# A change to a kernel

A Trainium2 kernel in Tile. Each change is traced through the code before it is run; then its result is given, and at the end why.

## The inputs

From the reference program:

~~~python
D_MODEL = 1024
BATCH = 1
SEQ = 256
DEPTH = 2
HEAD_DIM = 64
A_HEADS = 8
A_WIDTH = A_HEADS * HEAD_DIM
B_WIDTH = 512
C_GROUPS = 4
C_WIDTH = 512
D_HEADS = 8
D_WIDTH = D_HEADS * HEAD_DIM
MOBA_BLOCK = 256
MOBA_TOPK = 3
MOBA_Q_CHUNK = 128
CONV_K = 31
SGU_CHUNK = 128
SB_Q_BLOCK = 128
D_FF = 2816
ROPE_THETA = 10000.0
RMS_EPS = 1e-6
LN_EPS = 1e-5
N_EVEN = (DEPTH + 1) // 2
N_ODD = DEPTH // 2
AB_IN = 3 * A_WIDTH + 2 * B_WIDTH
CD_IN = 2 * C_WIDTH + 3 * D_WIDTH
kernel_name = "hybrid_moba_conv_gmlp_stickbreak_trunk"
_first_inputs = setup_inputs
_narrow_inputs = setup_inputs
_drawn_inputs = setup_inputs
def setup_inputs(seed: int = 0) -> dict:
    key = jax.random.key(seed)
    ks = jax.random.split(key, 17)
    f32 = jnp.float32
    nrm = lambda k, shape, s: jax.random.normal(k, shape, f32) * s
    return {
        'x': jax.random.normal(ks[0], (BATCH, SEQ, D_MODEL), f32),
        'norm_g': 1.0 + nrm(ks[1], (DEPTH, 6, D_MODEL), 0.02),
        'ffn_w_gate': nrm(ks[2], (DEPTH, 2, D_MODEL, D_FF), D_MODEL ** -0.5),
        'ffn_w_up': nrm(ks[3], (DEPTH, 2, D_MODEL, D_FF), D_MODEL ** -0.5),
        'ffn_w_down': nrm(ks[4], (DEPTH, 2, D_FF, D_MODEL), D_FF ** -0.5),
        'ab_w_in': nrm(ks[5], (N_EVEN, D_MODEL, AB_IN), D_MODEL ** -0.5),
        'ab_w_out': nrm(ks[6], (N_EVEN, A_WIDTH + B_WIDTH, D_MODEL), (A_WIDTH + B_WIDTH) ** -0.5),
        'conv_w': nrm(ks[7], (N_EVEN, CONV_K, B_WIDTH), CONV_K ** -0.5),
        'conv_b': nrm(ks[8], (N_EVEN, B_WIDTH), 0.02),
        'conv_ln_g': 1.0 + nrm(ks[9], (N_EVEN, B_WIDTH), 0.02),
        'conv_ln_b': nrm(ks[10], (N_EVEN, B_WIDTH), 0.02),
        'cd_w_in': nrm(ks[11], (N_ODD, D_MODEL, CD_IN), D_MODEL ** -0.5),
        'cd_w_out': nrm(ks[12], (N_ODD, C_WIDTH + D_WIDTH, D_MODEL), (C_WIDTH + D_WIDTH) ** -0.5),
        'sgu_ln_g': 1.0 + nrm(ks[13], (N_ODD, C_WIDTH), 0.02),
        'sgu_ln_b': nrm(ks[14], (N_ODD, C_WIDTH), 0.02),
        'sgu_w': nrm(ks[15], (N_ODD, C_GROUPS, SGU_CHUNK, SGU_CHUNK), SGU_CHUNK ** -0.5),
        'sgu_b': 1.0 + nrm(ks[16], (N_ODD, C_GROUPS, SGU_CHUNK), 0.02),
    }
def setup_inputs(seed=0):
    import zlib
    import numpy as np
    out = dict(_first_inputs(seed))
    spreads = {}
    factors = {}
    for name, (base, spread) in spreads.items():
        noise = np.random.default_rng([zlib.crc32(name.encode()), seed]).standard_normal(out[name].shape)
        drawn = base * np.exp(spread * noise) if base else spread * noise
        out[name] = __import__('jax').numpy.asarray(drawn.astype(out[name].dtype))
    for name, factor in factors.items():
        out[name] = (out[name] * factor).astype(out[name].dtype)
    return out
def setup_inputs(seed=0):
    out = dict(_narrow_inputs(seed))
    wider = {'conv_ln_g': 3.53, 'conv_ln_b': 3.83, 'sgu_ln_g': 12.0, 'sgu_ln_b': 12.0, 'sgu_b': 9.97}
    for name, times in wider.items():
        mean = out[name].mean()
        out[name] = (mean + times * (out[name] - mean)).astype(out[name].dtype)
    return out
def setup_inputs(seed=0):
    import zlib
    import numpy as np
    out = dict(_drawn_inputs(seed))
    spreads = {}
    factors = {}
    for name, (base, spread) in spreads.items():
        noise = np.random.default_rng([zlib.crc32(name.encode()), seed]).standard_normal(out[name].shape)
        drawn = base * np.exp(spread * noise) if base else spread * noise
        out[name] = __import__('jax').numpy.asarray(drawn.astype(out[name].dtype))
    for name, factor in factors.items():
        out[name] = (out[name] * factor).astype(out[name].dtype)
    return out
~~~

## The kernel

This version passes the check below.

~~~python
import math
from contextlib import ExitStack
import numpy as np
import concourse.bass as bass
import concourse.tile as tile
from concourse import mybir
from concourse._compat import with_exitstack
F32 = mybir.dt.float32
F32R = mybir.dt.float32r
BF16 = mybir.dt.bfloat16
AF = mybir.ActivationFunctionType
ALU = mybir.AluOpType
AX = mybir.AxisListType
P = 128
D = 1024
KD = D // P
FF = 2816
FC = 256
NFC = FF // FC
NH = 8
HD = 64
CW = 512
TAPS = 31
PAD = TAPS - 1
NEG = -1e30
PRE_SCALE = 1.0 / 32.0
NW = 12
NRAW = 3
SIDE, EARLY = 13, 5
C_ID, C_ONES, C_MEAN, C_CAUSW, C_ROPE, C_MNEG, C_MSTRICT = 0, 128, 256, 384, 512, 768, 1024
C_KEEP, C_END = 768, 1280
def f32v(ap):
    return ap.bitcast(F32)
@with_exitstack
def trunk(ctx, tc, x, norm_g, w_gate, w_up, w_down, ab_in, ab_out, conv_w, conv_b, conv_g, conv_bb,
          cd_in, cd_out, sgu_g, sgu_b, sgu_w, sgu_bs, consts, out):
    nc = tc.nc
    cp = ctx.enter_context(tc.tile_pool(name="cp", bufs=1))
    wp = ctx.enter_context(tc.tile_pool(name="wp", bufs=1))
    sp = ctx.enter_context(tc.tile_pool(name="sp", bufs=1))
    pp = ctx.enter_context(tc.tile_pool(name="pp", bufs=1, space=bass.MemoryType.PSUM))
    def ps_acc(name, t):
        return pp.tile([P, 512], F32, tag=f"acc{t}", name=name, bufs=2)
    def ps_mm(name):
        return pp.tile([P, 512], F32, tag="mm", name=name, bufs=2)
    def ps_tr(name):
        return pp.tile([P, 512], F32, tag="tr", name=name, bufs=2)
    xs = [cp.tile([P, D], F32, name=f"x{t}") for t in range(2)]
    cst = cp.tile([P, C_KEEP], F32, name="cst")
    ident = cst[:, C_ID:C_ID + P]
    ones = cst[:, C_ONES:C_ONES + P]
    meanw = cst[:, C_MEAN:C_MEAN + P]
    causw = cst[:, C_CAUSW:C_CAUSW + P]
    mhalf = cp.tile([P, 1], F32, name="mhalf")
    nc.gpsimd.memset(mhalf, -0.5)
    early = cp.tile([P, 1], F32, name="early")
    nc.scalar.activation(early, mhalf, AF.Silu)
    def prep(loads, name):
        raw = wp.tile([P, 2048], F32, tag="raw", name=f"raw_{name}", bufs=NRAW)
        for dst, src in loads(raw):
            nc.sync.dma_start(dst, src)
        units = []
        for u in range(2):
            hi = wp.tile([P, 1024], F32R, tag="hi", name=f"hi{u}_{name}", bufs=NW)
            lo = wp.tile([P, 1024], F32R, tag="lo", name=f"lo{u}_{name}", bufs=NW)
            r = raw[:, u * 1024:(u + 1) * 1024]
            nc.scalar.activation(hi, r, AF.Copy)
            nc.vector.tensor_tensor(lo, r, f32v(hi), op=ALU.subtract)
            units.append((hi, lo))
        return units
    def prep_gu(l, j, c):
        units = []
        for half in range(2):
            def loads(raw):
                v = raw.rearrange("p (k g f) -> p k g f", k=4, g=2)
                rows = slice(half * 512, half * 512 + 512)
                cols = slice(c * FC, (c + 1) * FC)
                if (l, j, c, half) == (0, 0, 0, 0):
                    return [(v[:, k:k + 2, g, :], w[l, j, half * 512 + k * P:half * 512 + (k + 2) * P, cols].rearrange("(k p) f -> p k f", p=P))
                            for k in (0, 2) for g, w in ((0, w_gate), (1, w_up))]
                return [(v[:, :, g, :], w[l, j, rows, cols].rearrange("(k p) f -> p k f", p=P))
                        for g, w in ((0, w_gate), (1, w_up))]
            units += prep(loads, f"gu{l}{j}_{c}_{half}")
        return [(hi[:, o:o + 512], lo[:, o:o + 512]) for hi, lo in units for o in (0, 512)]
    def prep_in(w, c, name):
        units = []
        for half in range(2):
            def loads(raw):
                v = raw.rearrange("p (k f) -> p k f", k=4)
                return [(v, w[0, half * 512:half * 512 + 512, c * 512:(c + 1) * 512].rearrange("(k p) f -> p k f", p=P))]
            units += prep(loads, f"{name}_{c}_{half}")
        return [(hi[:, o:o + 512], lo[:, o:o + 512]) for hi, lo in units for o in (0, 512)]
    def prep_rows(w, r0, name):
        def loads(raw):
            v = raw.rearrange("p (k f) -> p k f", k=2)
            return [(v, w[r0:r0 + 256, :].rearrange("(k p) f -> p k f", p=P))]
        return prep(loads, name)
    def mm3(ps, xh, xl, wh, wl, first, last):
        nc.tensor.matmul(ps, xh, wh, start=first, stop=False)
        nc.tensor.matmul(ps, xh, wl, start=False, stop=False)
        nc.tensor.matmul(ps, xl, wh, start=False, stop=last)
    def transposes(src, name, n=4):
        ps = ps_tr(name)
        for i in range(n):
            nc.tensor.transpose(ps[:, i * P:(i + 1) * P], src[:, i * P:(i + 1) * P], ident)
        return ps
    def split(ps, hi, lo):
        nc.scalar.activation(hi, ps, AF.Copy)
        nc.vector.tensor_tensor(lo, ps, f32v(hi), op=ALU.subtract)
    def xT_tiles(t, name):
        hi = sp.tile([P, KD, P], F32R, tag=f"xh{t}", name=f"xh{t}_{name}")
        lo = sp.tile([P, KD, P], F32R, tag=f"xl{t}", name=f"xl{t}_{name}")
        return hi, lo
    def in_turn(dst, src):
        tc.keep_in_program_order(nc.sync.dma_start(dst, src))
    def row_of(row, n):
        return bass.AP(tensor=row.tensor, offset=row.offset, ap=[[0, P], [1, n]])
    def g_row(l, i):
        g = sp.tile([P, D], F32, tag="g", name=f"g{l}_{i}", bufs=2)
        in_turn(g, row_of(norm_g[l, i], D))
        return g
    def rstd_of(s, eps, name):
        v = sp.tile([P, 2], F32, tag="rv", name=f"v_{name}", bufs=4)
        nc.vector.tensor_scalar(v[:, 0:1], s[:, 0:1], s[:, 1:2], eps, op0=ALU.add, op1=ALU.add)
        nc.gpsimd.tensor_tensor(v[:, 1:2], v[:, 0:1], mhalf, op=ALU.pow)
        return v[:, 1:2]
    def pre_norm(t, g, name):
        s = sp.tile([P, 2], F32, tag="rs", name=f"s2_{name}{t}", bufs=4)
        hi, lo = xT_tiles(t, name)
        for j in range(2):
            c = slice(j * 512, (j + 1) * 512)
            y = sp.tile([P, 512], F32, tag="y", name=f"y{j}_{name}{t}", bufs=2)
            nc.vector.tensor_tensor(y, xs[t][:, c], g[:, c], op=ALU.mult)
            ps = transposes(y, f"xT{j}_{name}{t}")
            split(ps, hi[:, 4 * j:4 * j + 4].rearrange("p a b -> p (a b)"), lo[:, 4 * j:4 * j + 4].rearrange("p a b -> p (a b)"))
        for j in range(2):
            c = slice(j * 512, (j + 1) * 512)
            junk = sp.tile([P, 512], F32, tag="y", name=f"j2{j}_{name}{t}", bufs=2)
            nc.scalar.activation(junk, xs[t][:, c], AF.Square, scale=PRE_SCALE, accum_out=s[:, j:j + 1])
        return hi, lo, rstd_of(s, 1e-6, f"p{name}{t}")
    def post_norm(t, acc, g, half, name, last=False):
        sc = PRE_SCALE * (2.0 if half else 1.0)
        eps = 1e-6 * (4.0 if half else 1.0)
        s = sp.tile([P, 2], F32, tag="rs", name=f"s1_{name}{t}", bufs=4)
        tg = sp.tile([P, D], F32, tag="tg", name=f"tg_{name}{t}", bufs=1)
        for j in range(2):
            junk = sp.tile([P, 512], F32, tag="y", name=f"j1{j}_{name}{t}", bufs=2)
            nc.scalar.activation(junk, acc[j], AF.Square, scale=sc, accum_out=s[:, j:j + 1])
        r = rstd_of(s, eps, f"q{name}{t}")
        for j in range(2):
            nc.vector.tensor_tensor(tg[:, j * 512:(j + 1) * 512], acc[j], g[:, j * 512:(j + 1) * 512], op=ALU.mult)
        n = 4 if last else 2
        for j in range(n):
            c = slice(j * D // n, (j + 1) * D // n)
            nc.vector.scalar_tensor_tensor(xs[t][:, c], tg[:, c], r, xs[t][:, c], op0=ALU.mult, op1=ALU.add)
            if last:
                nc.sync.dma_start(out[0, t * P:(t + 1) * P, c], xs[t][:, c])
    def rows_product(t, acc, hi, lo, kts, units, first, last):
        for j in range(2):
            for i, kt in enumerate(kts):
                wh, wl = units[i]
                mm3(acc[j], hi[:, kt, :], lo[:, kt, :], wh[:, j * 512:(j + 1) * 512], wl[:, j * 512:(j + 1) * 512],
                    first and i == 0, last and i == len(kts) - 1)
    def ffn(l, j, pre, tail, hooks=()):
        gu_u, dn_u, hT, acc = {}, {}, {}, {}
        def GU(t, c):
            if c not in gu_u:
                gu_u[c] = prep_gu(l, j, c)
            hi, lo, r = pre[t]
            ps = ps_mm(f"gu{l}{j}_{t}_{c}")
            for k in range(KD):
                wh, wl = gu_u[c][k]
                mm3(ps, hi[:, k, :], lo[:, k, :], wh, wl, k == 0, k == KD - 1)
            sg = sp.tile([P, FC], F32, tag="p", name=f"sg{l}{j}_{t}_{c}", bufs=2)
            nc.scalar.activation(sg, ps[:, 0:FC], AF.Silu, scale=r)
            h = sp.tile([P, FC], F32, tag="pts", name=f"h{l}{j}_{t}_{c}", bufs=2)
            nc.vector.scalar_tensor_tensor(h, ps[:, FC:2 * FC], r, sg, op0=ALU.mult, op1=ALU.mult)
            hT[t, c] = h
        def T(t, c):
            h = hT[t, c]
            ps = transposes(h, f"hT{l}{j}_{t}_{c}", 2)
            d = sp.tile([P, 4, P], F32R, tag=("qT", "kT")[t], name=f"hs{l}{j}_{t}_{c}", bufs=2)
            hi, lo = d[:, 0:2, :], d[:, 2:4, :]
            split(ps[:, 0:FC], hi.rearrange("p a b -> p (a b)"), lo.rearrange("p a b -> p (a b)"))
            hT[t, c] = (hi, lo)
        def Dn(t, c):
            if c not in dn_u:
                dn_u[c] = prep_rows(w_down[l, j], c * FC, f"dn{l}{j}_{c}")
            if c == 0:
                acc[t] = [ps_acc(f"f{l}{j}_{t}_{i}", t) for i in range(2)]
            hi, lo = hT[t, c]
            rows_product(t, acc[t], hi, lo, (0, 1), dn_u[c], c == 0, c == NFC - 1)
            if c == NFC - 1:
                tail(t, acc[t])
        seq = [(GU, 0, 0)]
        for c in range(NFC):
            if c + 1 < NFC:
                seq.append((GU, 0, c + 1))
            seq.append((T, 0, c))
            if c > 0:
                seq.append((T, 1, c - 1))
            if c + 1 == NFC:
                seq.append((Dn, 0, c))
                seq.append((GU, 1, c))
                seq.append((Dn, 1, c - 1))
                seq.append((T, 1, c))
                seq.append((Dn, 1, c))
            else:
                seq.append((GU, 1, c))
                seq.append((Dn, 0, c))
                if c > 0:
                    seq.append((Dn, 1, c - 1))
        hooks = dict(hooks)
        for i, (f, t, c) in enumerate(seq):
            if i in hooks:
                hooks[i]()
            f(t, c)
    def in_proj(t, c, units, pre, name):
        hi, lo, _ = pre[t]
        ps = ps_mm(f"{name}_{t}_{c}")
        for k in range(KD):
            mm3(ps, hi[:, k, :], lo[:, k, :], units[k][0], units[k][1], k == 0, k == KD - 1)
        return ps
    def tok(name, bufs=4):
        return sp.tile([P, 512], F32, tag="tok", name=name, bufs=bufs)
    turns = [(0, 0), (0, 1), (1, 0), (1, 1)] + [(t, ci) for ci in (2, 3, 4) for t in range(2)]
    def even_mixer(pre, tail):
        nm = "ab"
        units, oT = {}, {}
        order = [4, 3, 0, 1, 2]
        sg, qT, kT, va = {}, {}, {}, {}
        hpad = sp.tile([P, 4, PAD + 256], F32, tag="hpad", name="hpad")
        nc.gpsimd.memset(hpad[:, :, 256:256 + PAD], 0.0)
        cacc = sp.tile([P, 4, 256], F32, tag="cacc", name="cacc")
        cs = {}
        def rope_tables(t):
            cs[t] = sp.tile([P, P], F32, tag="cs", name=f"cs{t}", bufs=2)
            nc.vector.tensor_scalar(cs[t], cst[:, C_ROPE + t * P:C_ROPE + (t + 1) * P], pre[t][2], None, op0=ALU.mult)
        def rope(t, ps, name):
            v = ps.rearrange("p (h d) -> p h d", d=HD)
            t1 = tok(f"t1_{name}{t}")
            t2 = tok(f"t2_{name}{t}")
            t1v = t1.rearrange("p (h d) -> p h d", d=HD)
            t2v = t2.rearrange("p (h d) -> p h d", d=HD)
            c = cs[t][:, None, 0:HD].to_broadcast([P, NH, HD])
            s0 = cs[t][:, None, HD:HD + 32].to_broadcast([P, NH, 32])
            s1 = cs[t][:, None, HD + 32:2 * HD].to_broadcast([P, NH, 32])
            nc.vector.tensor_tensor(t1v, v, c, op=ALU.mult)
            nc.vector.tensor_tensor(t2v[:, :, 0:32], v[:, :, 32:64], s0, op=ALU.mult)
            nc.vector.tensor_tensor(t2v[:, :, 32:64], v[:, :, 0:32], s1, op=ALU.mult)
            nc.vector.tensor_tensor(t1, t1, t2, op=ALU.add)
            pt = transposes(t1, f"rT_{name}{t}")
            d = sp.tile([P, 4, P], F32, tag=name, name=f"{name}{t}", bufs=2)
            nc.scalar.activation(d.rearrange("p a b -> p (a b)"), pt, AF.Copy, scale=0.125 if name == "qT" else 1.0)
            return d
        def attention(t):
            oh, ol = xT_tiles(t, "oT")
            oT[t] = (oh, ol)
            nk = t + 1
            hb = 4 // nk
            w = nk * P
            po = ps_acc(f"po{t}", 0)
            nc.tensor.matmul(po, idb, zb, start=True, stop=False, skip_group_check=True)
            for b in range(NH // hb):
                s = ps_mm(f"s{t}_{b}")
                sv = s.rearrange("p (h k) -> p h k", k=w)
                mk = mneg[:, P - t * P:2 * P].rearrange("p (o k) -> p o k", o=1).to_broadcast([P, hb, w])
                nc.tensor.matmul(sv, idb, mk, start=True, stop=False, skip_group_check=True)
                heads = [2 * (b * hb % 4 + i) + b * hb // 4 for i in range(hb)]
                for i, h in enumerate(heads):
                    r = slice((h % 2) * HD, (h % 2) * HD + HD)
                    for a in range(nk):
                        nc.tensor.matmul(sv[:, i, a * P:(a + 1) * P], qT[t][r, h // 2, :], kT[a][r, h // 2, :],
                                         start=False, stop=True, skip_group_check=True)
                mx = sp.tile([P, 12], F32, tag="mx", name=f"mx{t}_{b}", bufs=3)
                nc.vector.tensor_reduce(mx[:, 0:hb], sv, axis=AX.X, op=ALU.max, negate=True)
                p = sp.tile([P, 512], F32, tag="p", name=f"p{t}_{b}", bufs=2)
                pv = p.rearrange("p (h k) -> p h k", k=w)
                for i in range(hb):
                    nc.scalar.activation(pv[:, i, :], sv[:, i, :], AF.Exp, bias=mx[:, i:i + 1], accum_out=mx[:, 4 + i:5 + i])
                nc.vector.reciprocal(mx[:, 8:8 + hb], mx[:, 4:4 + hb])
                nc.vector.tensor_tensor(pv, pv, mx[:, 8:8 + hb, None].to_broadcast([P, hb, w]), op=ALU.mult)
                pt = transposes(p, f"pT{t}_{b}")
                pts = sp.tile([P, 512], F32, tag="pts", name=f"pts{t}_{b}", bufs=2)
                nc.scalar.activation(pts, pt, AF.Copy)
                for i, h in enumerate(heads):
                    for a in range(nk):
                        nc.tensor.matmul(po[(h % 2) * HD:(h % 2) * HD + HD, (h // 2) * P:(h // 2 + 1) * P], va[a][:, h * HD:(h + 1) * HD],
                                         pts[:, (i * nk + a) * P:(i * nk + a + 1) * P], start=False, stop=(a == nk - 1), skip_group_check=True)
            split(po, oh[:, 0:4].rearrange("p a b -> p (a b)"), ol[:, 0:4].rearrange("p a b -> p (a b)"))
        side = sp.tile([P, 4, 256], F32, tag="tg", name="cside", bufs=1)
        def side_taps(taps, lo, hi):
            for j in taps:
                for i in range(2):
                    c = slice(2 * i, 2 * i + 2)
                    total = side[:, c, lo:hi]
                    y = total if j == 0 else sp.tile([P, 2, 256], F32, tag="y", name=f"cy{j}_{i}_{lo}", bufs=2)[:, :, 0:hi - lo]
                    nc.gpsimd.tensor_tensor(y, hpad[:, c, PAD - j + lo:PAD - j + hi], cwT[:, c, j:j + 1].to_broadcast([P, 2, hi - lo]), op=ALU.mult)
                    if j > 0:
                        nc.gpsimd.tensor_tensor(total, total, y, op=ALU.add)
        def conv():
            side_taps(range(EARLY), 0, P)
            side_taps(range(EARLY, SIDE), 0, 2 * P)
            pc = [ps_acc(f"conv{i}", 1) for i in range(2)]
            for j in range(SIDE, TAPS):
                for i in range(4):
                    src = hpad[:, i, PAD - j:PAD - j + 256]
                    acc = pc[i // 2][:, (i % 2) * 256:(i % 2) * 256 + 256]
                    if j == SIDE:
                        nc.vector.tensor_scalar(acc, src, cwT[:, i, j:j + 1], cvec[:, i:i + 1], op0=ALU.mult, op1=ALU.add)
                    else:
                        nc.vector.scalar_tensor_tensor(acc, src, cwT[:, i, j:j + 1], acc, op0=ALU.mult, op1=ALU.add)
            for i in range(2):
                c = slice(2 * i, 2 * i + 2)
                nc.vector.tensor_tensor(cacc[:, c, :], pc[i].rearrange("p (a b) -> p a b", a=2), side[:, c, :], op=ALU.add)
        def conv_norm():
            pm = ps_tr("cmean")
            for i in range(4):
                nc.tensor.matmul(pm[:, 0:256], meanw, cacc[:, i, :], start=(i == 0), stop=(i == 3))
            nc.vector.tensor_tensor(cacc, cacc, pm[:, None, 0:256].to_broadcast([P, 4, 256]), op=ALU.subtract)
            sq = sp.tile([P, 4, 256], F32, tag="tg", name="csq", bufs=1)
            nc.scalar.activation(sq, cacc, AF.Square)
            pvr = ps_tr("cvar")
            for t in range(2):
                for i in range(4):
                    nc.tensor.matmul(pvr[:, 64 * t:64 * t + 1], sq[:, i, (1 - t) * P:(2 - t) * P], meanw[:, 0:1], start=(i == 0), stop=(i == 3))
            pb = ps_tr("crstd")
            for t in range(2):
                v = sp.tile([P, 2], F32, tag="rv", name=f"cv{t}", bufs=4)
                nc.vector.tensor_scalar(v[:, 0:1], pvr[:, 64 * t:64 * t + 1], 1e-5, None, op0=ALU.add)
                nc.gpsimd.tensor_tensor(v[:, 1:2], v[:, 0:1], mhalf, op=ALU.pow)
                dg = sp.tile([P, P], F32, tag="dg", name=f"dg{t}", bufs=2)
                nc.vector.tensor_scalar(dg, ident, v[:, 1:2], None, op0=ALU.mult)
                nc.tensor.matmul(pb[:, (1 - t) * P:(2 - t) * P], ones, dg, start=True, stop=True)
            nc.vector.tensor_tensor(cacc, cacc, pb[:, None, 0:256].to_broadcast([P, 4, 256]), op=ALU.mult)
            for i in range(4):
                nc.scalar.activation(cacc[:, i, :], cacc[:, i, :], AF.Silu, bias=cvec[:, 8 + i:9 + i], scale=cvec[:, 4 + i:5 + i])
            for t in range(2):
                oh, ol = oT[t]
                src = cacc[:, :, (1 - t) * P:(2 - t) * P]
                nc.scalar.activation(oh[:, 4:8, :], src, AF.Copy)
                nc.vector.tensor_tensor(ol[:, 4:8, :], src, f32v(oh[:, 4:8, :]), op=ALU.subtract)
        def evac(t, ci, ps):
            if ci == 0:
                sg[t] = tok(f"sg{t}")
                nc.scalar.activation(sg[t], ps, AF.Sigmoid, scale=pre[t][2])
            elif ci == 1:
                h = tok(f"hc{t}")
                nc.vector.scalar_tensor_tensor(h, ps, pre[t][2], sg[t], op0=ALU.mult, op1=ALU.mult)
                pt = transposes(h, f"hcT{t}")
                nc.scalar.activation(hpad[:, :, (1 - t) * P:(2 - t) * P], pt.rearrange("p (a b) -> p a b", b=P), AF.Copy)
            elif ci == 2:
                rope_tables(t)
                qT[t] = rope(t, ps, "qT")
            elif ci == 3:
                kT[t] = rope(t, ps, "kT")
            else:
                va[t] = sp.tile([P, 512], F32, tag="va", name=f"va{t}", bufs=2)
                nc.scalar.activation(va[t], ps, AF.Copy, scale=pre[t][2])
        ow = []
        def proj(t, ci):
            if ci not in units:
                units[ci] = prep_in(ab_in, order[ci], nm)
            evac(t, ci, in_proj(t, ci, units[ci], pre, nm))
        def out_proj(t):
            if not ow:
                ow.extend(prep_rows(ab_out[0], 256 * i, f"abo{i}") for i in range(4))
            acc = [ps_acc(f"m0_{t}_{i}", t) for i in range(2)]
            for i in range(4):
                rows_product(t, acc, oT[t][0], oT[t][1], (2 * i, 2 * i + 1), ow[i], i == 0, i == 3)
            tail(t, acc)
        for t, ci in turns:
            proj(t, ci)
            if (t, ci) == (1, 0):
                side_taps(range(EARLY), P, 2 * P)
            if ci == 4:
                attention(t)
        conv()
        conv_norm()
        for t in range(2):
            out_proj(t)
    def odd_mixer(pre, tail):
        nm = "cd"
        units, oT = {}, {}
        order = [2, 3, 4, 1, 0]
        qT, kT, vs = {}, {}, {}
        gb = sp.tile([P, 2, 512], F32, tag="hpad", name="sgu_gb")
        lng, lnb = gb[:, 0, :], gb[:, 1, :]
        for dst, src in ((lng, sgu_g), (lnb, sgu_b)):
            row = src[0]
            in_turn(dst, row_of(row, 512))
        both = sp.tile([P, 2, 512], F32, tag="cacc", name="vl")
        vl = [both[:, t, :] for t in range(2)]
        def oT_of(t):
            if t not in oT:
                oT[t] = xT_tiles(t, "oT2")
            return oT[t]
        def headsT(t, ps, sc, name):
            s = tok(f"tk_{name}{t}")
            nc.scalar.activation(s, ps, AF.Copy, scale=sc)
            pt = transposes(s, f"sT_{name}{t}")
            d = sp.tile([P, 4, P], F32, tag=name, name=f"s{name}{t}", bufs=2)
            nc.vector.tensor_copy(d.rearrange("p a b -> p (a b)"), pt)
            return d
        def stick(t):
            oh, ol = oT_of(t)
            po = ps_acc(f"so{t}", 0)
            nc.tensor.matmul(po, idb, zb, start=True, stop=False, skip_group_check=True)
            nk = t + 1
            w = nk * P
            hb = 4 // nk
            for b in range(NH // hb):
                heads = [2 * (b * hb % 4 + i) + b * hb // 4 for i in range(hb)]
                z = ps_mm(f"z{t}_{b}")
                zv = z.rearrange("p (h k) -> p h k", k=w)
                nc.tensor.matmul(zv, idb, mstrict[:, None, 0:w].to_broadcast([P, hb, w]), start=True, stop=False, skip_group_check=True)
                for i, h in enumerate(heads):
                    r = slice((h % 2) * HD, (h % 2) * HD + HD)
                    for a in range(nk):
                        nc.tensor.matmul(zv[:, i, a * P:(a + 1) * P], qT[t][r, h // 2, :], kT[t - a][r, h // 2, :],
                                         start=False, stop=True, skip_group_check=True)
                G = sp.tile([P, 512], F32, tag="p", name=f"G{t}_{b}", bufs=2)
                nc.scalar.activation(G, z, AF.Sigmoid, scale=-1.0)
                A = tok(f"A{t}_{b}")
                nc.scalar.activation(A, z, AF.Sigmoid)
                C = sp.tile([P, 512], F32, tag="pts", name=f"C{t}_{b}", bufs=2)
                for i in range(hb):
                    c = slice(i * w, (i + 1) * w)
                    nc.vector.tensor_tensor_scan(C[:, c], G[:, c], ones[:, 0:1].to_broadcast([P, w]), 1.0, ALU.mult, ALU.mult)
                Av = A.rearrange("p (h k) -> p h k", k=w)
                Cv = C.rearrange("p (h k) -> p h k", k=w)
                nc.vector.tensor_tensor(Av[:, :, 1:w], Av[:, :, 1:w], Cv[:, :, 0:w - 1], op=ALU.mult)
                pt = transposes(A, f"aT{t}_{b}")
                AT = tok(f"AT{t}_{b}")
                nc.scalar.activation(AT, pt, AF.Copy)
                for i, h in enumerate(heads):
                    for a in range(nk):
                        nc.tensor.matmul(po[(h % 2) * HD:(h % 2) * HD + HD, (h // 2) * P:(h // 2 + 1) * P], vs[t - a][:, h * HD:(h + 1) * HD],
                                         AT[:, (i * nk + a) * P:(i * nk + a + 1) * P], start=False, stop=(a == nk - 1), skip_group_check=True)
            split(po, oh[:, 4:8].rearrange("p a b -> p (a b)"), ol[:, 4:8].rearrange("p a b -> p (a b)"))
        def evac(t, ci, ps):
            r = pre[t][2]
            if ci == 0:
                r8 = sp.tile([P, 1], F32, tag="r8", name=f"r8_{t}", bufs=2)
                nc.vector.tensor_scalar(r8, r, 0.125, None, op0=ALU.mult)
                qT[t] = headsT(t, ps, r8, "qT")
            elif ci == 1:
                kT[t] = headsT(t, ps, r, "kT")
            elif ci == 2:
                vs[t] = sp.tile([P, 512], F32, tag="va", name=f"sv{t}", bufs=2)
                nc.scalar.activation(vs[t], ps, AF.Copy, scale=r)
            elif ci == 3:
                v = tok(f"gv{t}")
                nc.scalar.activation(v, ps, AF.Gelu_apprx_tanh, scale=r)
                st = sp.tile([P, 8], F32, tag="bn", name=f"bn{t}", bufs=2)
                nc.vector.bn_stats(st[:, 0:6], v)
                mv = sp.tile([P, 4], F32, tag="mv", name=f"mv{t}", bufs=2)
                nc.vector.bn_aggr(mv[:, 0:2], st[:, 0:6])
                nc.vector.tensor_scalar(mv[:, 2:3], mv[:, 1:2], 1e-5, None, op0=ALU.add)
                nc.gpsimd.tensor_tensor(mv[:, 3:4], mv[:, 2:3], mhalf, op=ALU.pow)
                nc.vector.tensor_scalar(v, v, mv[:, 0:1], mv[:, 3:4], op0=ALU.subtract, op1=ALU.mult)
                nc.vector.tensor_tensor(v, v, lng, op=ALU.mult)
                nc.vector.tensor_tensor(vl[t], v, lnb, op=ALU.add)
            else:
                u = tok(f"gu{t}")
                nc.scalar.activation(u, ps, AF.Gelu_apprx_tanh, scale=r)
                pm = ps_acc(f"mix{t}", 0)
                for g in range(4):
                    nc.tensor.matmul(pm[:, g * P:(g + 1) * P], swT[:, g, :], vl[t][:, g * P:(g + 1) * P], start=True, stop=True)
                for g in range(4):
                    c = slice(g * P, (g + 1) * P)
                    nc.vector.scalar_tensor_tensor(u[:, c], pm[:, c], sbT[:, g:g + 1], u[:, c], op0=ALU.add, op1=ALU.mult)
                oh, ol = oT_of(t)
                pt = transposes(u, f"ocT{t}")
                split(pt, oh[:, 0:4].rearrange("p a b -> p (a b)"), ol[:, 0:4].rearrange("p a b -> p (a b)"))
        ow = []
        def proj(t, ci):
            if ci not in units:
                units[ci] = prep_in(cd_in, order[ci], nm)
            evac(t, ci, in_proj(t, ci, units[ci], pre, nm))
        def out_proj(t):
            if not ow:
                ow.extend(prep_rows(cd_out[0], 256 * i, f"cdo{i}") for i in range(4))
            acc = [ps_acc(f"m1_{t}_{i}", t) for i in range(2)]
            for i in range(4):
                rows_product(t, acc, oT[t][0], oT[t][1], (2 * i, 2 * i + 1), ow[i], i == 0, i == 3)
            tail(t, acc)
        for t, ci in turns:
            proj(t, ci)
        for t in range(2):
            stick(t)
        for t in range(2):
            out_proj(t)
    nc.scalar.dma_start(cst[:, 0:P], consts[:, 0:P])
    g0 = sp.tile([P, D], F32, tag="g", name="g0_0", bufs=2)
    for j in range(2):
        c = slice(j * 512, (j + 1) * 512)
        nc.sync.dma_start(xs[0][:, c], x[0, 0:P, c])
        nc.scalar.dma_start(g0[:, c], row_of(norm_g[0, 0, c], 512))
    pre = {0: pre_norm(0, g0, "l0f0")}
    def second_tile():
        nc.sync.dma_start(xs[1], x[0, P:2 * P, :])
        pre[1] = pre_norm(1, g0, "l0f0")
    idb = cp.tile([P, P], BF16, name="idb")
    nc.vector.tensor_copy(idb, ident)
    zb = cp.tile([P, 512], BF16, name="zb")
    nc.vector.memset(zb, 0.0)
    mneg = cp.tile([P, 2 * P], BF16, name="mneg")
    mstrict = cp.tile([P, 2 * P], BF16, name="mstrict")
    cwT = cp.tile([P, 4, TAPS], F32, name="cwT")
    cvec = cp.tile([P, 12], F32, name="cvec")
    swT = cp.tile([P, 4, P], F32, name="swT")
    sbT = cp.tile([P, 4], F32, name="sbT")
    small = {}
    def small_loads():
        in_turn(cst[:, P:C_KEEP], consts[:, P:C_KEEP])
        masks = sp.tile([P, 512], F32, tag="tok", name="masks", bufs=4)
        in_turn(masks[:, 0:C_END - C_KEEP], consts[:, C_KEEP:C_END])
        nc.gpsimd.tensor_copy(mneg, masks[:, 0:2 * P])
        nc.gpsimd.tensor_copy(mstrict, masks[:, 2 * P:4 * P])
        small["cw"] = sp.tile([P, 512], F32, tag="tok", name="cw_sb", bufs=4)
        in_turn(small["cw"][0:TAPS, :], conv_w[0])
        small["cv"] = sp.tile([12, P], F32, tag="dg", name="cv_sb", bufs=2)
        for i, vv in enumerate((conv_b, conv_g, conv_bb)):
            in_turn(small["cv"][4 * i:4 * i + 4], vv[0].rearrange("(a b) -> a b", b=P))
        small["sw"] = sp.tile([P, 4, P], F32, tag="tok", name="sw_sb", bufs=4)
        in_turn(small["sw"], sgu_w[0].rearrange("g t s -> t g s"))
        small["sb"] = sp.tile([4, P], F32, tag="dg", name="sbt_sb", bufs=2)
        in_turn(small["sb"], sgu_bs[0])
    def small_weights():
        cw_sb, cv_sb, sw_sb, sbt_sb = (small[k] for k in ("cw", "cv", "sw", "sb"))
        pt = ps_tr("cwT_ps")
        for i in range(4):
            nc.tensor.transpose(pt[:, i * 32:i * 32 + TAPS], cw_sb[0:TAPS, i * P:(i + 1) * P], ident[0:TAPS, 0:TAPS])
        nc.tensor.transpose(pt[:, P:P + 12], cv_sb, ident[0:12, 0:12])
        nc.vector.tensor_copy(cwT, pt[:, 0:P].rearrange("p (i j) -> p i j", j=32)[:, :, 0:TAPS])
        nc.vector.tensor_copy(cvec, pt[:, P:P + 12])
        pt = ps_tr("swT_ps")
        for g in range(4):
            nc.tensor.transpose(pt[:, g * P:(g + 1) * P], sw_sb[:, g, :], ident)
        nc.vector.tensor_tensor(swT, pt.rearrange("p (g t) -> p g t", t=P), causw[:, None, :].to_broadcast([P, 4, P]), op=ALU.mult)
        pt = ps_tr("sbT_ps")
        nc.tensor.transpose(pt[:, 0:4], sbt_sb, ident[0:4, 0:4])
        nc.vector.tensor_copy(sbT, pt[:, 0:4])
    state = {"pre": pre}
    def tail_of(l, i_post, half, nxt, name):
        gp = {}
        def tail(t, acc):
            if not gp:
                gp["post"] = g_row(l, i_post)
                if nxt is not None:
                    gp["pre"] = g_row(*nxt)
            post_norm(t, acc, gp["post"], half, name, last=nxt is None)
            if nxt is not None:
                state.setdefault("next", {})[t] = pre_norm(t, gp["pre"], name)
        return tail
    def step(run, *args):
        run(*args)
        state["pre"] = state.pop("next", None)
    for l in range(2):
        step(ffn, l, 0, state["pre"], tail_of(l, 1, True, (l, 2), f"l{l}m"), ((1, second_tile), (6, small_loads)) if l == 0 else ())
        if l == 0:
            small_weights()
        step(even_mixer if l == 0 else odd_mixer, state["pre"], tail_of(l, 3, False, (l, 4), f"l{l}f1"))
        step(ffn, l, 1, state["pre"], tail_of(l, 5, True, (1, 0) if l == 0 else None, f"l{l + 1}f0"))
def constants():
    c = np.zeros((P, C_END), np.float32)
    i = np.arange(P)
    c[:, C_ID:C_ID + P] = np.eye(P)
    c[:, C_ONES:C_ONES + P] = 1.0
    c[:, C_MEAN:C_MEAN + P] = 1.0 / CW
    c[:, C_CAUSW:C_CAUSW + P] = i[:, None] >= i[None, :]
    c[:, C_MNEG + P:C_MNEG + 2 * P] = np.where(i[None, :] >= i[:, None], 0.0, NEG)
    c[:, C_MSTRICT:C_MSTRICT + P] = np.where(i[None, :] > i[:, None], 0.0, NEG)
    inv = np.float32(10000.0) ** (-np.arange(0, HD, 2, dtype=np.float32) / np.float32(HD))
    for t in range(2):
        ang = (t * P + P - 1 - i).astype(np.float32)[:, None] * inv[None, :].astype(np.float32)
        cos, sin = np.cos(ang), np.sin(ang)
        c[:, C_ROPE + t * P:C_ROPE + (t + 1) * P] = np.concatenate([cos, cos, -sin, sin], axis=1)
    return c
_INS = ['x', 'norm_g', 'ffn_w_gate', 'ffn_w_up', 'ffn_w_down', 'ab_w_in', 'ab_w_out', 'conv_w', 'conv_b', 'conv_ln_g', 'conv_ln_b',
        'cd_w_in', 'cd_w_out', 'sgu_ln_g', 'sgu_ln_b', 'sgu_w', 'sgu_b']
TURNED = {'x': (1,), 'sgu_w': (2, 3), 'sgu_b': (2,)}
def turned(a, axes):
    for ax in axes:
        s = a.shape
        a = np.flip(a.reshape(s[:ax] + (s[ax] // P, P) + s[ax + 1:]), ax + 1).reshape(s)
    return a
def kernel(**inputs):
    import concourse.bacc as _bacc
    from concourse.bass_utils import run_bass_kernel_spmd as _run
    nc = _bacc.Bacc("TRN2", target_bir_lowering=False, num_devices=1)
    arrays, args = {}, []
    for name in _INS + ['consts']:
        a = constants() if name == 'consts' else np.asarray(inputs[name])
        if name in TURNED:
            a = turned(a, TURNED[name])
        a = np.ascontiguousarray(a)
        arrays[f"in_{name}_dram"] = a
        args.append(nc.dram_tensor(f"in_{name}_dram", a.shape, mybir.dt.from_np(a.dtype), kind="ExternalInput").ap())
    args.append(nc.dram_tensor("out_0_dram", (1, 256, D), F32, kind="ExternalOutput").ap())
    with tile.TileContext(nc) as tc:
        trunk(tc, *args)
    r = _run(nc, [arrays], core_ids=[0])
    return np.ascontiguousarray(turned(r.results[0]["out_0_dram"], (1,)))
~~~

## The check

Each version is built for the chip and then run in the instruction-level simulator with its race detector on. The run must end, and the outputs must be finite and agree with the reference within bounds. A version can fail by a data race, a semaphore race, a deadlock, NaN or inf, wrong values, a read of memory that it has not written, or a refusal by the build. The simulator fills memory that was never written with NaN and refuses most reads of bytes that still belong to an earlier tile. Tile gives a tile its slot at its first write; tiles of one tag take their slots in the order in which the code first writes them, while other ready work may be reordered; a deadlock over slots is found when the kernel is built.

## Change 1, to the kernel above

~~~diff
--- before.py
+++ after.py
@@ -68,6 +68,8 @@
             nc.vector.tensor_tensor(lo, r, f32v(hi), op=ALU.subtract)
             units.append((hi, lo))
         return units
+    def halves(t):
+        return [(xs[t][:, o:o + 512], x[0, t * P:(t + 1) * P, o:o + 512]) for o in (0, 512)]
     def prep_gu(l, j, c):
         units = []
         for half in range(2):
@@ -75,9 +77,10 @@
                 v = raw.rearrange("p (k g f) -> p k g f", k=4, g=2)
                 rows = slice(half * 512, half * 512 + 512)
                 cols = slice(c * FC, (c + 1) * FC)
-                if (l, j, c, half) == (0, 0, 0, 0):
-                    return [(v[:, k:k + 2, g, :], w[l, j, half * 512 + k * P:half * 512 + (k + 2) * P, cols].rearrange("(k p) f -> p k f", p=P))
-                            for k in (0, 2) for g, w in ((0, w_gate), (1, w_up))]
+                if (l, j, c) == (0, 0, 0):
+                    pairs = [(v[:, k:k + 2, g, :], w[l, j, half * 512 + k * P:half * 512 + (k + 2) * P, cols].rearrange("(k p) f -> p k f", p=P))
+                             for k in (0, 2) for g, w in ((0, w_gate), (1, w_up))]
+                    return pairs[:2] + halves(1) + pairs[2:] if half == 0 else pairs
                 return [(v[:, :, g, :], w[l, j, rows, cols].rearrange("(k p) f -> p k f", p=P))
                         for g, w in ((0, w_gate), (1, w_up))]
             units += prep(loads, f"gu{l}{j}_{c}_{half}")
@@ -116,7 +119,7 @@
     def row_of(row, n):
         return bass.AP(tensor=row.tensor, offset=row.offset, ap=[[0, P], [1, n]])
     def g_row(l, i):
-        g = sp.tile([P, D], F32, tag="g", name=f"g{l}_{i}", bufs=2)
+        g = sp.tile([P, D], F32, tag="g", name=f"g{l}_{i}", bufs=1)
         in_turn(g, row_of(norm_g[l, i], D))
         return g
     def rstd_of(s, eps, name):
@@ -124,15 +127,15 @@
         nc.vector.tensor_scalar(v[:, 0:1], s[:, 0:1], s[:, 1:2], eps, op0=ALU.add, op1=ALU.add)
         nc.gpsimd.tensor_tensor(v[:, 1:2], v[:, 0:1], mhalf, op=ALU.pow)
         return v[:, 1:2]
-    def pre_norm(t, g, name):
+    def pre_norm(t, gi, name):
         s = sp.tile([P, 2], F32, tag="rs", name=f"s2_{name}{t}", bufs=4)
         hi, lo = xT_tiles(t, name)
         for j in range(2):
-            c = slice(j * 512, (j + 1) * 512)
+            ps = transposes(xs[t][:, j * 512:(j + 1) * 512], f"xT{j}_{name}{t}")
             y = sp.tile([P, 512], F32, tag="y", name=f"y{j}_{name}{t}", bufs=2)
-            nc.vector.tensor_tensor(y, xs[t][:, c], g[:, c], op=ALU.mult)
-            ps = transposes(y, f"xT{j}_{name}{t}")
-            split(ps, hi[:, 4 * j:4 * j + 4].rearrange("p a b -> p (a b)"), lo[:, 4 * j:4 * j + 4].rearrange("p a b -> p (a b)"))
+            gk = gT[:, gi * KD + 4 * j:gi * KD + 4 * j + 4, None].to_broadcast([P, 4, P])
+            nc.vector.tensor_tensor(y.rearrange("p (a b) -> p a b", b=P), ps.rearrange("p (a b) -> p a b", b=P), gk, op=ALU.mult)
+            split(y, hi[:, 4 * j:4 * j + 4].rearrange("p a b -> p (a b)"), lo[:, 4 * j:4 * j + 4].rearrange("p a b -> p (a b)"))
         for j in range(2):
             c = slice(j * 512, (j + 1) * 512)
             junk = sp.tile([P, 512], F32, tag="y", name=f"j2{j}_{name}{t}", bufs=2)
@@ -163,6 +166,17 @@
                     first and i == 0, last and i == len(kts) - 1)
     def ffn(l, j, pre, tail, hooks=()):
         gu_u, dn_u, hT, acc = {}, {}, {}, {}
+        def both(_, c):
+            gu_u[c] = prep_gu(l, j, c)
+            if 1 not in pre:
+                pre[1] = pre_norm(1, 0, "l0f0")
+            ps = [ps_mm(f"gu{l}{j}_{t}_{c}") for t in range(2)]
+            for u in range(0, KD, 2):
+                for t in range(2):
+                    for k in (u, u + 1):
+                        mm3(ps[t], pre[t][0][:, k, :], pre[t][1][:, k, :], *gu_u[c][k], k == 0, k == KD - 1)
+            for t in range(2):
+                gated(t, c, ps[t])
         def GU(t, c):
             if c not in gu_u:
                 gu_u[c] = prep_gu(l, j, c)
@@ -171,6 +185,9 @@
             for k in range(KD):
                 wh, wl = gu_u[c][k]
                 mm3(ps, hi[:, k, :], lo[:, k, :], wh, wl, k == 0, k == KD - 1)
+            gated(t, c, ps)
+        def gated(t, c, ps):
+            r = pre[t][2]
             sg = sp.tile([P, FC], F32, tag="p", name=f"sg{l}{j}_{t}_{c}", bufs=2)
             nc.scalar.activation(sg, ps[:, 0:FC], AF.Silu, scale=r)
             h = sp.tile([P, FC], F32, tag="pts", name=f"h{l}{j}_{t}_{c}", bufs=2)
@@ -192,7 +209,8 @@
             rows_product(t, acc[t], hi, lo, (0, 1), dn_u[c], c == 0, c == NFC - 1)
             if c == NFC - 1:
                 tail(t, acc[t])
-        seq = [(GU, 0, 0)]
+        first = (l, j) == (0, 0)
+        seq = [(both, 0, 0) if first else (GU, 0, 0)]
         for c in range(NFC):
             if c + 1 < NFC:
                 seq.append((GU, 0, c + 1))
@@ -206,7 +224,8 @@
                 seq.append((T, 1, c))
                 seq.append((Dn, 1, c))
             else:
-                seq.append((GU, 1, c))
+                if c > 0 or not first:
+                    seq.append((GU, 1, c))
                 seq.append((Dn, 0, c))
                 if c > 0:
                     seq.append((Dn, 1, c - 1))
@@ -491,20 +510,27 @@
             stick(t)
         for t in range(2):
             out_proj(t)
+    zb = cp.tile([P, 512], BF16, name="zb")
+    nc.vector.memset(zb, 0.0)
+    warm = ps_tr("warm")
+    for i in range(8):
+        nc.tensor.matmul(warm, zb[:, 0:P], zb, start=True, stop=True)
     nc.scalar.dma_start(cst[:, 0:P], consts[:, 0:P])
-    g0 = sp.tile([P, D], F32, tag="g", name="g0_0", bufs=2)
-    for j in range(2):
-        c = slice(j * 512, (j + 1) * 512)
-        nc.sync.dma_start(xs[0][:, c], x[0, 0:P, c])
-        nc.scalar.dma_start(g0[:, c], row_of(norm_g[0, 0, c], 512))
-    pre = {0: pre_norm(0, g0, "l0f0")}
-    def second_tile():
-        nc.sync.dma_start(xs[1], x[0, P:2 * P, :])
-        pre[1] = pre_norm(1, g0, "l0f0")
+    gT = cp.tile([P, 6 * KD], F32, name="gT")
+    gt_sb = sp.tile([6 * KD, P], F32, tag="gt", name="gt_sb", bufs=1)
+    def g_rows(n):
+        return gt_sb[n * KD:(n + 1) * KD], norm_g[n // 3, 2 * (n % 3)].rearrange("(k p) -> k p", p=P)
+    def g_columns(n0, n1):
+        pt = ps_tr(f"gT{n0}")
+        nc.tensor.transpose(pt[:, 0:KD * n1], gt_sb[0:KD * n1], ident[0:KD * n1, 0:KD * n1])
+        nc.vector.tensor_copy(gT[:, KD * n0:KD * n1], pt[:, KD * n0:KD * n1])
+    nc.scalar.dma_start(*g_rows(0))
+    for dst, src in halves(0):
+        nc.sync.dma_start(dst, src)
+    g_columns(0, 1)
+    pre = {0: pre_norm(0, 0, "l0f0")}
     idb = cp.tile([P, P], BF16, name="idb")
     nc.vector.tensor_copy(idb, ident)
-    zb = cp.tile([P, 512], BF16, name="zb")
-    nc.vector.memset(zb, 0.0)
     mneg = cp.tile([P, 2 * P], BF16, name="mneg")
     mstrict = cp.tile([P, 2 * P], BF16, name="mstrict")
     cwT = cp.tile([P, 4, TAPS], F32, name="cwT")
@@ -513,6 +539,8 @@
     sbT = cp.tile([P, 4], F32, name="sbT")
     small = {}
     def small_loads():
+        for n in range(1, 6):
+            in_turn(*g_rows(n))
         in_turn(cst[:, P:C_KEEP], consts[:, P:C_KEEP])
         masks = sp.tile([P, 512], F32, tag="tok", name="masks", bufs=4)
         in_turn(masks[:, 0:C_END - C_KEEP], consts[:, C_KEEP:C_END])
@@ -548,17 +576,15 @@
         def tail(t, acc):
             if not gp:
                 gp["post"] = g_row(l, i_post)
-                if nxt is not None:
-                    gp["pre"] = g_row(*nxt)
             post_norm(t, acc, gp["post"], half, name, last=nxt is None)
             if nxt is not None:
-                state.setdefault("next", {})[t] = pre_norm(t, gp["pre"], name)
+                state.setdefault("next", {})[t] = pre_norm(t, 3 * nxt[0] + nxt[1] // 2, name)
         return tail
     def step(run, *args):
         run(*args)
         state["pre"] = state.pop("next", None)
     for l in range(2):
-        step(ffn, l, 0, state["pre"], tail_of(l, 1, True, (l, 2), f"l{l}m"), ((1, second_tile), (6, small_loads)) if l == 0 else ())
+        step(ffn, l, 0, state["pre"], tail_of(l, 1, True, (l, 2), f"l{l}m"), ((5, small_loads), (20, lambda: g_columns(1, 6))) if l == 0 else ())
         if l == 0:
             small_weights()
         step(even_mixer if l == 0 else odd_mixer, state["pre"], tail_of(l, 3, False, (l, 4), f"l{l}f1"))
~~~

### Trace

1. The diff, hunk by hunk.
 - `halves(t)`: new; (dst, src) pairs for the two 512-column halves of `xs[t]`.
 - `prep_gu`: for (0,0,0) both halves now use four DMAs, and half 0 carries `halves(1)` between them.
 - `g_row`: tag `g` goes from 2 slots to 1.
 - `pre_norm`: takes an index `gi`. It transposes raw `xs[t]`, multiplies the PSUM result by columns of `gT` into `y`, then splits `y`.
 - `ffn`: new `both` and `gated`; `seq` loses (GU,1,0) for the first FFN.
 - Prologue: `zb` moves up, eight `warm` matmuls use tag `tr`, `gT` and `gt_sb` (tag `gt`) appear with `g_rows` and `g_columns`, and `g0` and `second_tile` go.
 - `small_loads`: five more DMAs into `gt_sb`.
 - `tail_of` and hooks: gain index `3 * nxt[0] + nxt[1] // 2`; hooks at 5 and 20.

2. Names and first reads. `pre_norm` reads `gT`, a name of `trunk` bound before the first call `pre = {0: pre_norm(0, 0, "l0f0")}`. `g_columns(0, 1)` stands before that call and writes `gT[:, 0:8]`. Its transpose reads `gt_sb[0:8]`, which `nc.scalar.dma_start(*g_rows(0))` writes, and `ident[0:8, 0:8]`, which the preceding scalar DMA writes. The output is [128, 8] in `pt[:, 0:8]`, and the copy reads exactly those columns. Tile derives the waits from these accesses.

3. Is any row of `gt_sb` read before being written? `g_columns(1, 6)` transposes `gt_sb[0:48]` into `pt[:, 0:48]` and copies columns 8 to 47. Rows 8n to 8n+7 for n = 1..5 come from `small_loads`. First `seq`: 0 `both`, 1 GU(0,1), 2 T(0,0), 3 Dn(0,0), 4 GU(0,2), 5 T(0,1), 6 T(1,0), 7 GU(1,1), 8 Dn(0,1), 9 Dn(1,0); six entries follow for each middle c. Hook 5 precedes T(0,1), where the old hook 6 also stood. Index 20 is Dn(0,3). Writes therefore precede the read in program order, and all 48 rows are present. The first user of `gT[:, 8:16]` is the tail at c = 10.

4. Are the gains the right ones? `g_rows(n)` loads `norm_g[n // 3, 2 * (n % 3)]`: n = 0..5 gives (0,0),(0,2),(0,4),(1,0),(1,2),(1,4). The lookup maps (0,2) to 1, (0,4) to 2, (1,0) to 3, (1,2) to 4 and (1,4) to 5. Row k of a block is g[128k..128k+127], so after the transpose `gT[p, 8n+k]` = g[128k+p]. In `pre_norm`, block i of half j holds x[token, 512j+128i+p], and `gk` column 4j+i supplies g[128(4j+i)+p]. The product is the same one, formed after the transpose instead of before.

5. Operand legality. The new multiply has one PSUM tensor (`ps`) and one SBUF broadcast; the Trainium skill's PSUM page allows VectorE a single PSUM tensor input. Output `y` is [128,512] F32 in SBUF. The `[:, a:b, None].to_broadcast` form has shape [P,4,P], matching both views. `split(y, ...)` then reads SBUF only, every operand starting at partition 0. The raw transpose takes F32 `xs` with the F32 identity, the same types as before.

6. `warm`: `zb` is memset earlier in the code, lhsT is [128,128], rhs [128,512], so the output fills exactly one bank of 512 fp32. Each matmul has `start=True, stop=True`; nothing accumulates across them and nothing reads them. PSUM tags stay at 2 slots each for acc0, acc1, mm and tr, eight banks. The later tenant of this slot is written by transposes on the same engine, after the slot is released.

7. `both`: `ps` takes both `mm` slots, first writes in order t = 0 then t = 1. For u = 0: t 0 with k = 0,1, then t 1 with k = 0,1; for u = 6 the last has k = 7 as stop. Could the interleaved groups clear one another's bits? A `first_mm` clears only the bank it writes, and two live tiles lie in different banks. `*gu_u[c][k]` supplies wh and wl, so `first` and `last` land in the right parameters. `pre[1]` exists by then: `if 1 not in pre`, after `prep_gu` has issued `halves(1)`. Both column halves of `xs[1]` are covered, rows 128 to 255.

8. Slots of tag `pts` (2). Now h(0,0) and h(1,0) occupy both before GU(0,1) wants a third. Can h(0,1) wait for ever? It needs h(0,0) released by the transposes of T(0,0), index 2. On PE those follow the matmuls of GU(0,1), whose `mm` slot is freed by the already-written sg and h of tile 0. The transposes read h(0,0) and need a `tr` slot; the earlier `tr` tiles are released by the `y` multiplies of `pre_norm(1)`, ahead of h(0,1) on VectorE. Nothing in T(0,0)'s transposes needs h(0,1). They run, the slot frees, and h(0,1) is written; the lo split of T(0,0) can follow it.

9. Next trips: h(0,2) at index 4 finds h(1,0) and h(0,1) live; T(0,1) at 5 releases one. T(0,1) needs h(0,1), already written, and a `tr` slot no later split holds. h(1,1) at 7 and h(0,3) at 10 similarly wait only on transposes that do not need them. In tag `p`, sg(0,1) waits for sg(0,0), whose reader is h(0,0). No cycle forms here.

10. Weights: c = 0 uses 4 of 12 hi/lo units, c = 1 makes 8, down rows 10, c = 2 makes 14. Two must come from c = 0, whose readers all lie in `both`; formerly GU(1,0) was one of them and sat later. `raw` (3 slots) still makes two per `prep_gu`, each freed by its own ACT and VectorE conversions.

11. Tag `g` with one slot: `g_row` is called once per `tail_of`, at t = 0. The prior row's last reader is `post_norm` for t = 1 of the previous stage, which is earlier in program order and depends only on earlier loads. Thus the in-order DMA cannot block what it waits for. Removing `g0` leaves no other tenant.

12. `y` in `pre_norm`: y0, y1, junk0, junk1 through two slots; each junk waits for the split of its predecessor, which stands earlier. Space: `g` gives back 4096 bytes per partition while `gT` adds 192 and `gt_sb` 512, a net decrease.

13. Weighing. The riskiest new access is h(0,1) taking a third `pts` place before T(0,0); it is closed by `ps = transposes(h, ...)` in `T`, which reads h(0,0) alone. The second is the 48-row transpose, closed by `for n in range(1, 6): in_turn(*g_rows(n))` ahead of hook 20. No fault was found; the expectation is that this version passes.

Verdict before the run: it passes the check (chance of passing: 89 in 100).

### Result

The version passed the check. It also gave the right result on a Trainium2 chip.

## Why change 1 passed

A near version read memory that it had not written, or went out of bounds:

~~~text
RuntimeError: Attempt to read data for sbuf tensor gT_86 (id: 12) accessed memory that's uninitialized
~~~

From that version to this one:

~~~diff
--- before.py
+++ after.py
@@ -558,5 +558,4 @@
     def small_weights():
         cw_sb, cv_sb, sw_sb, sbt_sb = (small[k] for k in ("cw", "cv", "sw", "sb"))
-        g_columns(1, 6)
         pt = ps_tr("cwT_ps")
         for i in range(4):
@@ -586,5 +585,5 @@
         state["pre"] = state.pop("next", None)
     for l in range(2):
-        step(ffn, l, 0, state["pre"], tail_of(l, 1, True, (l, 2), f"l{l}m"), ((5, small_loads),) if l == 0 else ())
+        step(ffn, l, 0, state["pre"], tail_of(l, 1, True, (l, 2), f"l{l}m"), ((5, small_loads), (20, lambda: g_columns(1, 6))) if l == 0 else ())
         if l == 0:
             small_weights()
~~~

The weakest place is the moment at which columns 8 to 47 of `gT` come into being. `tail` runs inside `ffn`, in `Dn` under `if c == NFC - 1:`, and its `pre_norm(t, 3 * nxt[0] + nxt[1] // 2, name)` uses index 1 in the first FFN, hence `gT[:, 8:16]`.

In the near version `g_columns(1, 6)` stood in `small_weights`, which is called only after `step(ffn, l, 0, ...)` has returned. Both calls of that FFN's `tail` were therefore traced before those columns had any writer. A read traced before its write gets no wait for it, and the message names an uninitialized read of `gT_86`. It prints no instruction; the likely reader is the multiply by `gk` in the first tail.

This version hangs the call on `(20, lambda: g_columns(1, 6))`. Position 20 is `Dn(0,3)`, well before `Dn(0,10)`. The `small_loads` hook at 5 has by then traced the loads of `gt_sb` rows 8 to 47, and the scalar DMA before them wrote rows 0 to 7, so the 48-row transpose reads only written rows. That a reader must follow its writer in program order comes from the code order and the message.

The trace in hindsight. The forecast was right. Step 3 decided it: recounted, hook 5 precedes T(0,1), index 20 is Dn(0,3), and the first reader of columns 8 to 15 is the tail at c = 10. The near version's message confirms that this order matters. Step 4's index map also recounts correctly. The pass settles, for the checker, the doubts over the third `pts` tile, the 12 weight units and the single `g` slot in steps 8 to 11; the chip run also gave the right result. Step 13 ranked the `pts` slot first and the rows read by the 48-row transpose second; it did not name the order that the near version broke, the filling of the `gT` columns against the first tail, which step 3 had checked. No step rested on left-out lines.

To carry over. When a table replaces a per-use load and is filled in two parts by hooks, find the first reader of each part in traced order, callbacks such as `tail` included, and check that the fill and the loads behind it are traced before that reader.
